# A change to a kernel

A Trainium2 kernel in Tile for eight cores. Each change is traced through the code before it is run; then its result is given, and at the end why.

## The inputs

From the reference program:

~~~python
D_MODEL = 1024
BATCH = 1
SEQ = 512
DEPTH = 2
H_ATTN = 8
D_ATTN = 64
ATTN_QK = H_ATTN * 2 * D_ATTN
ATTN_V = H_ATTN * 2 * D_ATTN
Q_BLOCK = 128
N_BUCKETS = 32
MAX_DISTANCE = 128
H_MLSTM = 4
DK_MLSTM = 128
DV_MLSTM = 256
MLSTM_QK = H_MLSTM * DK_MLSTM
MLSTM_V = H_MLSTM * DV_MLSTM
N_MLSTM_GATES = 4
CONV_WIDTH = 3
MLSTM_CHUNK = 64
D_FF = ((8 * D_MODEL // 3 + 255) // 256) * 256
EPS = 1e-6
SPLIT_SIZES = (ATTN_QK, ATTN_QK, ATTN_V, MLSTM_QK, MLSTM_QK, MLSTM_V, MLSTM_V,
               N_MLSTM_GATES * H_MLSTM, D_MODEL, D_MODEL)
D_IN = 2 * ATTN_QK + ATTN_V + 2 * MLSTM_QK + 2 * MLSTM_V + N_MLSTM_GATES * H_MLSTM + 2 * D_MODEL
kernel_name = 'hybrid_diffattn_mlstm_encoder'
_drawn_inputs = setup_float32
def setup_float32(seed: int = 0) -> dict:
    key = jax.random.key(0)
    ks = jax.random.split(key, 24)
    nrm = jax.random.normal
    D = D_MODEL
    def gain(k, n):
        return 1.0 + 0.05 * nrm(k, (DEPTH, n), jnp.float32)
    ib = 0.1 * nrm(ks[13], (DEPTH, 2, H_MLSTM), jnp.float32)
    fb = jnp.linspace(3.0, 6.0, H_MLSTM, dtype=jnp.float32) + 0.1 * nrm(ks[14], (DEPTH, 2, H_MLSTM), jnp.float32)
    return {
        'x': nrm(ks[0], (BATCH, SEQ, D), jnp.float32),
        'rel_bias': 0.5 * nrm(ks[1], (N_BUCKETS, H_ATTN), jnp.float32),
        'ln_mix_pre': gain(ks[2], D),
        'ln_mix_post': gain(ks[3], D),
        'ln_ffn_pre': gain(ks[4], D),
        'ln_ffn_post': gain(ks[5], D),
        'w_in': nrm(ks[6], (DEPTH, D, D_IN), jnp.float32) * D ** -0.5,
        'lambda_q1': 0.1 * nrm(ks[7], (DEPTH, D_ATTN), jnp.float32),
        'lambda_k1': 0.1 * nrm(ks[8], (DEPTH, D_ATTN), jnp.float32),
        'lambda_q2': 0.1 * nrm(ks[9], (DEPTH, D_ATTN), jnp.float32),
        'lambda_k2': 0.1 * nrm(ks[10], (DEPTH, D_ATTN), jnp.float32),
        'attn_subln': gain(ks[11], 2 * D_ATTN),
        'mlstm_conv': nrm(ks[12], (DEPTH, CONV_WIDTH, 2 * MLSTM_QK), jnp.float32) * CONV_WIDTH ** -0.5,
        'mlstm_gate_bias': jnp.concatenate([ib, fb], axis=1),
        'mlstm_norm': gain(ks[15], MLSTM_V),
        'w_branch_attn': nrm(ks[16], (DEPTH, ATTN_V, D), jnp.float32) * ATTN_V ** -0.5,
        'w_branch_mlstm': nrm(ks[17], (DEPTH, MLSTM_V, D), jnp.float32) * MLSTM_V ** -0.5,
        'w_out': nrm(ks[18], (DEPTH, D, D), jnp.float32) * D ** -0.5,
        'w_gate_up': nrm(ks[19], (DEPTH, D, 2 * D_FF), jnp.float32) * D ** -0.5,
        'w_down': nrm(ks[20], (DEPTH, D_FF, D), jnp.float32) * D_FF ** -0.5,
    }
def setup_float32(seed=0):
    import zlib
    import numpy as np
    out = dict(_drawn_inputs(seed))
    spreads = {}
    factors = {'lambda_q2': 3.392}
    for name, (base, spread) in spreads.items():
        noise = np.random.default_rng([zlib.crc32(name.encode()), seed]).standard_normal(out[name].shape)
        drawn = base * np.exp(spread * noise) if base else spread * noise
        out[name] = __import__('jax').numpy.asarray(drawn.astype(out[name].dtype))
    for name, factor in factors.items():
        out[name] = (out[name] * factor).astype(out[name].dtype)
    return out
def setup_inputs():
    return {k: jnp.asarray(v).astype(jnp.bfloat16) for k, v in setup_float32(0).items()}
~~~

## The kernel

This version passes the check below. Parts that the changes do not touch are left out, as marked.

~~~python
import math
from contextlib import nullcontext
import numpy as np
import ml_dtypes
import concourse.bass as bass
from concourse import mybir
BF = mybir.dt.bfloat16
F32 = mybir.dt.float32
I32 = mybir.dt.int32
ALU = mybir.AluOpType
ACT = mybir.ActivationFunctionType
CORES = ("core_a", "core_b", "hbm")
GROUPS = [list(range(8))]
DEPTH = 2
NH = 2
HT = 256
TOK = 32
# ... lines 18 to 36 left out
def kernel(tc, ins, outs):
# ... lines 38 to 61 left out
    with (
        tc.sbuf_pool(name="const", bufs=1) as cp,
        tc.sbuf_pool(name="wts", bufs=1) as wp,
        tc.sbuf_pool(name="act", bufs=1) as ap_,
# ... lines 66 to 69 left out
    ):
        xr = ap_.tile([64, 1024], BF, name="xr")
        for hf in range(NH):
            nc.sync.dma_start(out=xr[hf * 32 : hf * 32 + 32, :], in_=ins["x"][0, bass.ds(pid_s * TOK + hf * HT, TOK), :])
        LN = ("ln_mix_pre", "ln_mix_post", "ln_ffn_pre", "ln_ffn_post")
# ... lines 75 to 85 left out
        def alloc_in(l):
            w = {}
            for nm in ("aq", "ak", "mq", "mk"):
# ... lines 89 to 103 left out
        def load_qk(l, w, names):
            src = {"aq": win(l, 0), "ak": win(l, 1024), "mq": win(l, 3072, hd), "mk": win(l, 3584, hd)}
            for nm in names:
                nc.sync.dma_start(out=w[nm][:], in_=src[nm])
        def alloc_mix(l, w):
            for nm in ("ga", "gm", "bra", "brm"):
                w[nm] = wp.tile([128, 8, 128], BF, name=f"w_{nm}{l}", tag=f"w_{nm}")
            w["out"] = wp.tile([128, 1024], BF, name=f"w_out{l}", tag="w_out")
        def load_mix(l, w, names):
            src = {
                "ga": win(l, 6160), "gm": win(l, 7184),
# ... lines 115 to 118 left out
            for nm in names:
                nc.sync.dma_start(out=w[nm][:], in_=src[nm])
# ... lines 121 to 129 left out
        def holds(w, names, src):
            for nm in names:
                if nm == "out":
                    spots = [w[nm][0:1, 0:1]]
                else:
                    at = {"tok": (0, 128, 256), "gu": (0, 352)}.get(nm, (0,))
                    spots = [w[nm][0:1, 0, c : c + 1] for c in at]
                    if nm == "dn":
                        spots.append(w[nm][0:1, 2, 0:1])
                for spot in spots:
                    nc.gpsimd.tensor_copy(spot, src)
        W = [alloc_in(0), alloc_in(1) if False else None]
        load_tok(0, W[0])
        for n_, nm in enumerate(LN[1:]):
            nc.scalar.dma_start(out=vecs_r[n_ * 16 : n_ * 16 + 16, :], in_=ins[nm][:, :].rearrange("l (k p) -> (l k) p", p=128))
        nc.scalar.dma_start(out=vecs_r[60:62, :], in_=ins["mlstm_norm"][:, :])
        nc.scalar.dma_start(out=vecs_r[62:64, :], in_=ins["attn_subln"][:, :])
        conv_in = ins["mlstm_conv"].rearrange("l t c -> (l t) c")
        nc.sync.dma_start(out=vecs_r[48:54, :], in_=conv_in[:, bass.ds(hd * 128, 128)])
        nc.sync.dma_start(out=vecs_r[54:60, :], in_=conv_in[:, bass.ds(hd * 128 + 512, 128)])
        gbr = cp.tile([1, DEPTH * 4], BF, name="gbr")
        nc.scalar.dma_start(out=gbr[:], in_=ins["mlstm_gate_bias"][:, :, :].rearrange("l g o -> o (l g)"))
        rb = cp.tile([32, 1], BF, name="rb")
        nc.scalar.dma_start(out=rb[:], in_=ins["rel_bias"][:, :])
        onehot = cp.tile([32, 1024], BF, name="onehot")
        nc.scalar.dma_start(out=onehot[:], in_=c_oh[:, :])
        cf = cp.tile([128, 4, 128], F32, name="cf")
        ident = cf[:, 0, :]
        ones_f = cf[:, 3, :]
        lamr = cp.tile([1, 4, DEPTH * 64], BF, name="lamr")
        for n_, nm in enumerate(("lambda_q1", "lambda_k1", "lambda_q2", "lambda_k2")):
            nc.scalar.dma_start(out=lamr[:, n_, :], in_=ins[nm][:, :].rearrange("(o l) d -> o (l d)", o=1))
        ones_b = cp.tile([128, 128], BF, name="ones_b")
        nc.vector.memset(ones_b[:], 1.0)
        mean_b = cp.tile([128, 128], BF, name="mean_b")
        nc.vector.memset(mean_b[:], 1.0 / 1024)
        one = cp.tile([128, 1], F32, name="one")
        nc.vector.memset(one[:], 1.0)
        onesr = cp.tile([1, 128], F32, name="onesr")
        nc.vector.memset(onesr[:], 1.0)
        epsr = cp.tile([1, TOK], F32, name="epsr")
        nc.vector.memset(epsr[:], EPS)
        xT = [ap_.tile([128, 8, TOK], F32, name=f"xT{hf}") for hf in range(NH)]
        vec0 = cp.tile([128, 16], F32, name="vec0")
        vecs = cp.tile([128, 64], F32, name="vecs")
        def gvec(nm, l):
            n_ = LN.index(nm)
            return vec0[:, l * 8 : l * 8 + 8] if n_ == 0 else vecs[:, (2 * n_ - 2 + l) * 8 : (2 * n_ - 2 + l) * 8 + 8]
        def rsqrt_of(dst, m, n, tag):
            P = dst.shape[0]
            y = wk.tile([P, n], F32, name=f"rs_y{tag}")
            t = wk.tile([P, n], F32, name=f"rs_t{tag}")
            nc.vector.tensor_scalar(y[:].bitcast(I32), m.bitcast(I32), -0.5, float(0x5F370000), op0=ALU.mult, op1=ALU.add)
            nc.vector.scalar_tensor_tensor(t[:], y[:], 0.6155076480504195, y[:], op0=ALU.mult, op1=ALU.mult)
            nc.vector.tensor_tensor(t[:], t[:], m, op=ALU.mult)
            nc.vector.scalar_tensor_tensor(t[:], t[:], -2.0450783982827136, t[:], op0=ALU.add, op1=ALU.mult)
            nc.vector.scalar_tensor_tensor(dst, t[:], 1.8799081414701022, y[:], op0=ALU.add, op1=ALU.mult)
        def rsqrt(dst, src, scale, n, tag):
            m = wk.tile([dst.shape[0], n], F32, name=f"rs_m{tag}")
            nc.vector.tensor_scalar(m[:], src, scale, EPS, op0=ALU.mult, op1=ALU.add)
            rsqrt_of(dst, m[:], n, tag)
        def bc_t(ap2):
            return ap2.unsqueeze(2).to_broadcast([128, 8, TOK])
        def bc_k(ap2):
            return ap2.unsqueeze(1).to_broadcast([128, 8, TOK])
        def normed(src3, g, dst, hook=None):
            sq = wk.tile([128, 8, TOK], BF, name="nsq")
            nc.vector.tensor_tensor(sq[:], src3, src3, op=ALU.mult)
            ps = pav.tile([128, TOK], F32, name="av")
            nc.tensor.matmul(ps[:], onesr[:], epsr[:], start=True, stop=False)
            for k in range(8):
                nc.tensor.matmul(ps[:], mean_b[:], sq[:, k, :], start=False, stop=(k == 7))
            t = wk.tile([128, 8, TOK], F32, name="pn")
            nc.vector.tensor_tensor(t[:], src3, bc_t(g), op=ALU.mult)
            if hook is not None:
                hook()
            r = wk.tile([128, TOK], F32, name="nr")
            rsqrt_of(r[:], ps[:], TOK, "n")
            nc.vector.tensor_tensor(dst, t[:], bc_k(r[:]), op=ALU.mult)
        def post_norm(yT, hf, g, padded=None):
            t = wk.tile([128, 8, TOK], F32, name="pn2")
            normed(yT[:], g, t[:])
            if padded is None:
                nc.vector.tensor_tensor(xT[hf][:], xT[hf][:], t[:], op=ALU.add)
            else:
                z = padded[:]
# ... lines 216 to 224 stand in the diff
                waits = []
                for (d, x), recv in zip(pairs, cc.sems):
                    inc = cc.remote_dma_broadcast_einops(d, x, remote_sem=recv, repeat="R p f -> S p R f")
                    waits.append((cc, recv, inc, d))
            def wait():
# ... lines 230 to 239 stand in the diff
                (recv,) = cc.sems
                inc = cc.remote_dma_broadcast_einops(
                    dst, src.rearrange("p m (s t) -> p m s t", s=8), remote_sem=recv,
# ... lines 243 to 255 stand in the diff
            v0ps = psc.tile([128, 16], BF, name="s")
            xtp = psc.tile([128, 8, 64], BF, name="s")
            for k in range(8):
                nc.tensor.transpose(xtp[:, k, :], xr[:, k * 128 : (k + 1) * 128], IDB[0:64, 0:64])
            nc.tensor.transpose(v0ps[:], vec0_r[:], IDB[0:16, 0:16])
# ... lines 261 to 271 stand in the diff
            rest = ("aq", "ak", "brm", "bra", "ga", "gm", "out", "gu", "dn")
            holds(W[0], rest, cur[1][0:1, 0, 0, 0:1])
            load_qk(0, W[0], ("aq", "ak"))
            nc.sync.dma_start(out=cf[:], in_=c_f[:, :, :])
            fix_gates(W[0])
            vps = psc.tile([128, 64], BF, name="s")
            nc.tensor.transpose(vps[:], vecs_r[:], IDB[0:64, 0:64])
            nc.vector.tensor_copy(vecs[:], vps[:])
        xz = []
        for hf in range(NH):
            t = cp.tile([128, 8, 128], BF, name=f"xz{hf}")
            nc.gpsimd.memset(t[:], 0.0)
            xz.append(t)
        zi = cp.tile([128, 4, 33], F32, name="zi")
        nc.vector.memset(zi[:], 0.0)
        ex = cp.tile([128, 2, 4], F32, name="ex")
        nc.vector.memset(ex[:], 0.0)
        M = cp.tile([33, 512], BF, name="M")
        nc.vector.memset(M[:], 0.0)
        vM = cp.tile([128, 4, 129], BF, name="vM")
        nc.vector.memset(vM[:, :, 128:129], 1.0)
        raws = []
        for nm in ("mqp", "mkp"):
            t = cp.tile([128, 514], BF, name=nm)
            nc.vector.memset(t[:, 0:1], 0.0)
            nc.vector.memset(t[:, 513:514], 0.0)
            raws.append(t)
        def inproj(l):
            w = W[l]
            a = dict(
                qT=ap_.tile([128, 512], BF, name="qT"), kT=ap_.tile([128, 512], BF, name="kT"),
                vA=ap_.tile([128, 4, 128], BF, name="vA"), sgo=ap_.tile([128, 4, 132], F32, name="sgo"),
                G=ap_.tile([128, 4, 4], F32, name="G"),
                tga=ap_.tile([128, 512], BF, name="tga"), tgm=ap_.tile([128, 512], BF, name="tgm"),
            )
            def copy(on_act, dst, src):
                if on_act:
                    nc.scalar.activation(dst, src, ACT.Copy)
                else:
                    nc.vector.tensor_copy(dst, src)
            def proj_steps(nm, hf, ps):
                def step(k):
                    return lambda: nc.tensor.matmul(
                        ps, w[nm][:, k, :], flat(cur[hf])[:, :, k], start=(k == 0), stop=(k == 7)
                    )
                return [step(k) for k in range(8)]
            def projT(nm, hf):
                ps = pp.tile([128, HT], F32, name="pp")[:]
                for step in proj_steps(nm, hf, ps):
                    step()
                return ps
            def tok_steps(b, ps):
                hf, b2 = divmod(b, 2)
                def step(k):
                    def go():
                        lhs = flat(cur[hf])[:, b2 * 128 : b2 * 128 + 128, k]
                        nc.tensor.matmul(ps, lhs, w["tok"][:, k, 0 : ps.shape[1]], start=(k == 0), stop=(k == 7))
                        if k == 0 and hf == 0:
                            nc.tensor.matmul(
                                ps[:, 384:388], ones_b[0:1, :], gbr[:, 4 * l : 4 * l + 4], start=False, stop=False,
                                skip_group_check=True,
                            )
                    return go
                return [step(k) for k in range(8)]
            def tok_evac(b, ps, on_act):
                if b < 2:
                    copy(True, a["G"][:, b, :], ps[:, 384:388])
                nc.scalar.activation(a["sgo"][:, b, 0 : ps.shape[1] - 256], ps[:, 256:], ACT.Tanh, scale=0.5)
                copy(on_act, vM[:, b, 0:128], ps[:, 128:256])
                copy(on_act, a["vA"][:, b, :], ps[:, 0:128])
            def tok(b):
# ... lines 343 to 346 left out
            def raw(n_, hf):
                copy(True, raws[n_][:, 1 + hf * HT : 1 + (hf + 1) * HT], projT(("mq", "mk")[n_], hf))
            def qk_evac(nm, hf, ps, on_act):
                copy(on_act, a["qT" if nm == "aq" else "kT"][:, hf * HT : (hf + 1) * HT], ps)
            def aq(hf):
                qk_evac("aq", hf, projT("aq", hf), True)
            def ak(hf):
                qk_evac("ak", hf, projT("ak", hf), True)
            def gates0():
                ps = pav.tile([128, 2, 4], F32, name="av")
                for b2 in range(2):
                    for k in range(8):
                        lhs = flat(cur[1])[:, b2 * 128 : b2 * 128 + 128, k]
# ... lines 360 to 380 left out
            a["qm"] = ap_.tile([128, 512], BF, name="qm")
            a["km"] = ap_.tile([128, 512], BF, name="km")
            def conv(n_, hf):
# ... lines 384 to 391 left out
                dst = (a["qm"], a["km"])[n_]
                def silu():
                    nc.vector.scalar_tensor_tensor(
                        dst[:, lo:hi], th[:, 0 : hi - lo], 1.0, c[:], op0=ALU.add, op1=ALU.mult
                    )
                return silu
            def gates_out(hf, which):
                sl = slice(hf * HT, (hf + 1) * HT)
                nm, dst = (("ga", a["tga"]), ("gm", a["tgm"]))[which]
                nc.scalar.activation(dst[:, sl], projT(nm, hf), ACT.Tanh, scale=0.5)
# ... lines 402 to 407 left out
            def gates3():
                F = a["F"]
                a_c = ap_.tile([128, 2, 4], F32, name="a_c")
                Fs = ap_.tile([128, 2, 4], F32, name="Fs")
# ... lines 412 to 419 left out
            a.update(gates0=gates0, gates_out=gates_out, gates1=gates1, gates2=gates2, gates3=gates3, conv=conv, projT=projT, tok=tok, raw=raw, aq=aq, ak=ak, log_gates=log_gates)
# ... lines 421 to 434 left out
        with tc.manual_schedule(**ordered):
# ... lines 436 to 457 left out
            load_mix(0, W[0], ("ga", "gm", "brm", "bra", "out"))
            load_ffn(0, W[0])
# ... lines 460 to 463 left out
            A["aq"](0)
            A["ak"](0)
# ... lines 466 to 489 left out
        for l in range(DEPTH):
            w = W[l]
            nxt = l + 1 < DEPTH
# ... lines 493 to 496 left out
            def att_mm(qb, pool, name):
                NMX[qb] = []
                for c in range(2):
# ... lines 500 to 504 left out
                    NMX[qb].append(s)
            def att_max(qb):
                P[qb] = ap_.tile([128, 2, 512], BF, name=f"p{qb}")
# ... lines 508 to 522 left out
            def att_t(qb):
                p, sm = P[qb], SM[qb]
                rr = ap_.tile([128, 2], F32, name=f"rr{qb}")
# ... lines 526 to 552 left out
            aG = [ap_.tile([128, 8, HT], BF, name=f"aG{hf}") for hf in range(NH)]
            def att_piece(hf):
                ors = wk.tile([128, 2], F32, name="ors")
                rsqrt(ors[:], OSS[hf][:], 1.0 / 128, 2, "o")
                tp2 = pp.tile([128, 2, 128], BF, name="pp")
                for b2 in range(2):
                    o, rr = O[hf * 2 + b2]
                    an = wk.tile([128, 128], BF, name="an")
                    nc.vector.tensor_scalar(an[:], o[:], rr[:, 0:1], ors[:, b2 : b2 + 1], op0=ALU.mult, op1=ALU.mult)
                    nc.tensor.transpose(tp2[:, b2, :], an[:], IDB)
                aT = wk.tile([128, HT], BF, name="aT")
                nc.scalar.activation(
                    aT[:], tp2[:].rearrange("p a b -> p (a b)"), ACT.Copy, scale=subln[:, l : l + 1]
                )
                return aG[hf][:], aT[:]
            order = tc.manual_schedule(**ordered)
            order.__enter__()
# ... lines 570 to 576 left out
            S = {}
            for silu in A["silu"]:
                silu()
            for jb in (1, 2, 0, 3):
                pool, name = (pav, "av") if jb == 3 else (psc, "s")
                S[jb] = pool.tile([128, 512], F32, name=name)
            def scores(jb):
                nc.tensor.matmul(S[jb][:], km[:, jb * 128 : (jb + 1) * 128], qm[:], start=True, stop=True)
# ... lines 585 to 587 left out
            fl = ap_.tile([128, 2, 4], F32, name="fl")
            def max_rows(d):
                nc.tensor.matmul(mb[d][:], ones_b[32 * d : 32 * d + 1, :], M[32 * d : 32 * d + 1, :], start=True, stop=True)
            def mask(d, jb):
                nc.tensor.matmul(
                    mb[d][:, jb * 128 : jb * 128 + 128], IDB, maskt[:, d, :], start=False, stop=True, skip_group_check=True
                )
            WT = {}
            def span(d, jb):
                return slice(jb * 128, 512) if d == 0 else slice(0, jb * 128 + 128)
            def weights_exp(d, jb):
                WT[d] = wk.tile([128, 512], F32, name=f"wt{d}")
                full = span(d, jb)
                nc.scalar.activation(WT[d][:, full], mb[d][:, full], ACT.Exp, scale=-1.0, bias=a_c[:, d, jb : jb + 1])
            def weights_mul(d, jb):
                full = span(d, jb)
                wst = ap_.tile([128, 512], BF, name=f"ws{d}{jb}")
                nc.vector.scalar_tensor_tensor(
                    wst[:, full], S[jb][:, full], 0.25 * 128 ** -0.5, WT[d][:, full], op0=ALU.mult, op1=ALU.mult
                )
                ws[d][jb] = wst
            gates_out = A["gates_out"]
            late = pav.tile([128, 512], F32, name="av")
            tok2 = late[:, 0:384]
            qk1 = [late[:, 0:HT], late[:, HT : 2 * HT]]
            fill = A["tok_steps"](2, tok2) + A["tok_steps"](3, spare[:, 0:384])
            fill += A["proj_steps"]("aq", 1, qk1[0]) + A["proj_steps"]("ak", 1, qk1[1])
            fill = iter(fill)
            def filler(n):
                for _ in range(n):
                    next(fill)()
            max_rows(0)
            mask(0, 0)
            filler(6)
            weights_exp(0, 0)
            max_rows(1)
            mask(1, 3)
            scores(0)
            scores(3)
            weights_exp(1, 3)
            weights_mul(0, 0)
            mask(0, 1)
            filler(2)
            scores(1)
            scores(2)
            weights_exp(0, 1)
            A["tok_evac"](2, tok2, False)
            weights_mul(1, 3)
            mask(1, 2)
            filler(4)
            weights_exp(1, 2)
            weights_mul(0, 1)
            mask(0, 2)
            filler(4)
            weights_exp(0, 2)
            weights_mul(1, 2)
            mask(1, 1)
            cps = spare[:, 384:512].bitcast(BF).rearrange("p (b c) -> p b c", b=4)
            for b in range(4):
                nc.tensor.transpose(cps[:, b, 0:33], M[:, b * 128 : (b + 1) * 128], IDB[0:33, 0:33])
            filler(4)
            weights_exp(1, 1)
            weights_mul(0, 2)
            mask(0, 3)
            filler(4)
            weights_exp(0, 3)
            A["tok_evac"](3, spare[:, 0:384], False)
            A["qk_evac"]("aq", 1, qk1[0], True)
            weights_mul(1, 1)
            mask(1, 0)
            filler(8)
            weights_exp(1, 0)
            nc.vector.tensor_tensor(fl[:], cps[:, :, 0:33:32].rearrange("p b d -> p d b"), Fs[:], op=ALU.add)
            weights_mul(0, 3)
# ... lines 662 to 667 stand in the diff
            den2 = wk.tile([128, 4, 2], F32, name="den2")
            AV = [None] * 4
            for ib, pool, name in ((3, pp, "pp"), (0, pav, "av"), (2, pp, "pp"), (1, pav, "av")):
                av = pool.tile([128, 2, 129], F32, name=name)
                isl = slice(ib * 128, ib * 128 + 128)
                for d in range(2):
                    js = list(range(0, ib + 1)) if d == 0 else list(range(3, ib - 1, -1))
                    for n_, jb in enumerate(js):
                        nc.tensor.matmul(
                            av[:, d, :], ws[d][jb][:, isl], vM[:, jb, :], start=(n_ == 0), stop=(n_ == len(js) - 1)
                        )
                AV[ib] = av
            att_mm(0, psc, "s")
            GT = {}
            def gate_mm(nm, hf, pool, name):
                ps = pool.tile([128, HT], F32, name=name)
                for step in A["proj_steps"](nm, hf, ps[:]):
                    step()
                GT[nm, hf] = ps
            def gate_tanh(nm, hf):
                dst = tga if nm == "ga" else tgm
                nc.scalar.activation(dst[:, hf * HT : (hf + 1) * HT], GT[nm, hf][:], ACT.Tanh, scale=0.5)
            gate_mm("ga", 0, pp, "pp")
            gate_mm("gm", 0, pav, "av")
            order4 = (3, 0, 2, 1)
            hts, hus = [None] * 4, [None] * 4
            for pr in (order4[0:2], order4[2:4]):
                dcol = {ib: AV[ib][:, :, 128:129].rearrange("p a b -> p (a b)") for ib in pr}
                for ib in pr:
                    nc.vector.scalar_tensor_tensor(den2[:, ib, :], dcol[ib], -1.0, fl[:, :, ib], op0=ALU.mult, op1=ALU.max)
                for ib in pr:
                    nc.vector.tensor_tensor(den[:, ib, :], den2[:, ib, :], dcol[ib], op=ALU.max)
                for ib in pr:
                    nc.vector.reciprocal(den[:, ib, :], den[:, ib, :])
                for ib in pr:
                    hts[ib] = ap_.tile([128, 128], F32, name=f"ht{ib}")
                    nc.scalar.activation(hts[ib][:], AV[ib][:, 0, 0:128], ACT.Copy, scale=den[:, ib, 0:1])
            for ib in order4:
                hu = ap_.tile([128, 128], F32, name=f"hu{ib}")
                nc.vector.scalar_tensor_tensor(
                    hu[:], AV[ib][:, 1, 0:128], den[:, ib, 1:2], hts[ib][:], op0=ALU.mult, op1=ALU.add
                )
# ... lines 710 to 717 stand in the diff
            att_mm(1, psc, "s")
            gate_mm("ga", 1, pav, "av")
            att_mm(2, pp, "pp")
# ... lines 721 to 736 stand in the diff
            att_t(0)
            att_t(1)
            att_v(0)
            wait_ss()
            pair = wk.tile([128, 1, 4], F32, name="pair")
            nc.vector.scalar_tensor_tensor(
                pair[:], ssG[:, bass.ds(hd_v * 2, 1), :], EPS, ssG[:, bass.ds(hd_v * 2 + 1, 1), :],
                op0=ALU.add, op1=ALU.add,
            )
            hrs = wk.tile([128, 4], F32, name="hrs")
            rsqrt_of(hrs[:], pair[:, 0, :], 4, "h")
            att_v(1)
            mT = wk.tile([128, NH, HT], BF, name="mT")
            hn = wk.tile([128, 4, 128], BF, name="hn")
            def mix_m(hf):
                pm_ = pp.tile([128, HT], F32, name="pp")
                for k in range(8):
                    nc.tensor.matmul(pm_[:], w["brm"][:, k, :], mG[hf][:, k, :], start=(k == 0), stop=(k == 7))
                return pm_
            def mix_a(hf):
                pa_ = pp.tile([128, HT], F32, name="pp")
                for k in range(8):
                    nc.tensor.matmul(pa_[:], w["bra"][:, k, :], aG[hf][:, k, :], start=(k == 0), stop=(k == 7))
                return pa_
            def m_piece(hf):
                tp2 = pp.tile([128, 2, 128], BF, name="pp")
                for b in (hf * 2, hf * 2 + 1):
                    nc.vector.tensor_scalar(hn[:, b, :], hm[:, b, :], hrs[:, b : b + 1], None, op0=ALU.mult)
                    nc.tensor.transpose(tp2[:, b % 2, :], hn[:, b, :], IDB)
                nc.scalar.activation(
                    mT[:, hf, :], tp2[:].rearrange("p a b -> p (a b)"), ACT.Copy, scale=mnorm[:, l : l + 1]
                )
                return mG[hf][:], mT[:, hf, :]
            wait_m0 = send(*m_piece(0))
            warm(4, psc, "s")
            att_max(2)
# ... lines 773 to 779 stand in the diff
            pm_ = mix_m(0)
            att_v(2)
            wait_a0()
            def evac_part(dst, ps, m2, act_only=False):
                if act_only or m2 % 2 == 0:
                    nc.scalar.activation(dst, ps, ACT.Copy, scale=0.5)
                else:
                    nc.vector.tensor_scalar(dst, ps, 0.5, None, op0=ALU.mult)
            def mix_merge(hf, pa_, pm_):
                sl = slice(hf * HT, (hf + 1) * HT)
                t1 = wk.tile([128, HT], F32, name="mg1")
                t2 = wk.tile([128, HT], F32, name="mg2")
                mg = wk.tile([128, HT], BF, name="mg")
                nc.vector.scalar_tensor_tensor(t2[:], tgm[:, sl], 1.0, pm_[:], op0=ALU.add, op1=ALU.mult)
                nc.vector.scalar_tensor_tensor(t1[:], tga[:, sl], 1.0, pa_[:], op0=ALU.add, op1=ALU.mult)
# ... lines 795 to 810 stand in the diff
                act = ACTS[hf]
                for m in ms:
                    n_ = 128 if m < 2 else 96
                    pg = pp.tile([128, HT], F32, name="pp")
                    pu = pp.tile([128, HT], F32, name="pp")
                    for off, ps in ((0, pg), (352, pu)):
                        for k in range(8):
                            nc.tensor.matmul(
                                ps[0:n_, :], w["gu"][:, k, off + m * 128 : off + m * 128 + n_], flat(hG)[:, :, k],
                                start=(k == 0), stop=(k == 7),
                            )
                    th = wk.tile([128, HT], BF, name="ffth")
                    t1 = wk.tile([128, HT], F32, name="fft1")
                    nc.scalar.activation(th[0:n_, :], pg[0:n_, :], ACT.Tanh, scale=0.5)
                    nc.vector.scalar_tensor_tensor(
                        t1[0:n_, :], th[0:n_, :], 1.0, pg[0:n_, :], op0=ALU.add, op1=ALU.mult
                    )
# ... lines 828 to 836 stand in the diff
                        mm = m2 * 2 + m
                        for k in range(3):
                            n_ = 128 if k < 2 else 96
                            nc.tensor.matmul(
# ... lines 841 to 893 stand in the diff
                    for q in range(4):
                        nc.tensor.matmul(
                            ops_[:, c * 128 : c * 128 + 128], xz[hf][:, 2 * q + c, :], IDB, start=(q == 0), stop=(q == 3)
# ... lines 897 to 925 stand in the diff
                A["aq"](0)
                A["ak"](0)
                log_set()
                warm(3)
                g1()
                rest = ("brm", "bra", "out", "gu", "dn")
                holds(W[l + 1], rest, cur[1][0:1, 0, 0, 0:1])
                load_mix(l + 1, W[l + 1], ("brm", "bra", "out"))
# ... lines 934 to 945 stand in the diff
            order.__exit__(None, None, None)
~~~

## The check

Each version is built for the chip and then run in the instruction-level simulator with its race detector on. The run must end, and the outputs must be finite and agree with the reference within bounds. A version can fail by a data race, a semaphore race, a deadlock, NaN or inf, wrong values, a read of memory that it has not written, or a refusal by the build. The simulator fills memory that was never written with NaN and refuses most reads of bytes that still belong to an earlier tile. Tile gives a tile its slot at its first write; tiles of one tag take their slots in the order in which the code first writes them, while other ready work may be reordered; a deadlock over slots is found when the kernel is built.

## Change 1, to the kernel above

~~~diff
--- before.py
+++ after.py
@@ -216,9 +216,9 @@
                 dst = bass.AP(tensor=z.tensor, offset=z.offset, ap=[list(z.ap[0]), [257, 4], [128, 2], [4, TOK]])
                 x4, t4 = (v[:].rearrange("p (q c) t -> p q c t", c=2) for v in (xT[hf], t))
                 nc.vector.tensor_tensor(dst, x4, t4, op=ALU.add)
-        def pre_norm(hf, g):
+        def pre_norm(hf, g, hook=None):
             ho = wk.tile([128, TOK, 8], BF, name="hown")
-            normed(xT[hf][:], g, ho[:].rearrange("p t k -> p k t"))
+            normed(xT[hf][:], g, ho[:].rearrange("p t k -> p k t"), hook)
             return ho
         def gather_start(*pairs, stream=None):
             with tc.collective(replica_groups=GROUPS, shared_outs=[d for d, _ in pairs], sems=len(pairs), stream=stream) as cc:
@@ -230,10 +230,21 @@
                 for cc, recv, inc, d in waits:
                     cc.wait_inc(recv, inc, acquire=[d])
             return wait
-        def gather_h(hf, ho, name):
-            t = ap_.tile([128, 8, TOK, 8], BF, name=name, tag=f"hG{hf}")
-            return t, gather_start((t[:].rearrange("p r t k -> p r (t k)"), ho[:].rearrange("p t k -> p (t k)")))
-        def rs_start(dst, src, hf):
+        class Exchange:
+            def __init__(self, outs_, stream):
+                self.block = tc.collective(replica_groups=GROUPS, shared_outs=outs_, sems=len(outs_), stream=stream)
+                self.cc = self.block.__enter__()
+                self.sems = iter(self.cc.sems)
+            def gather(self, dst, src):
+                recv = next(self.sems)
+                inc = self.cc.remote_dma_broadcast_einops(dst, src, remote_sem=recv, repeat="R p f -> S p R f")
+                return lambda: self.cc.wait_inc(recv, inc, acquire=[dst])
+            def gather_h(self, t, ho):
+                return self.gather(t[:].rearrange("p r t k -> p r (t k)"), ho[:].rearrange("p t k -> p (t k)"))
+            def close(self):
+                self.block.__exit__(None, None, None)
+        def rs_start(hf):
+            dst, src = yT[hf][:], part[hf][:]
             with tc.collective(
                 replica_groups=GROUPS, shared_outs=[dst], shared_ins=[src], sems=1, stream=f"rs{hf}"
             ) as cc:
@@ -243,13 +254,18 @@
                     reduce="R p m S t -> S p m t", op=ALU.add,
                 )
             return lambda: cc.wait_inc(recv, inc, acquire=[dst], acquire_for_writing=[src])
+        def flat2(t):
+            return t[:].rearrange("p r t k -> p r (t k)")
+        def gather_h(t, ho):
+            return gather_start((flat2(t), ho[:].rearrange("p t k -> p (t k)")))
+        def h_tile(name, hf):
+            return ap_.tile([128, 8, TOK, 8], BF, name=f"{name}{hf}", tag=f"{name}{hf}")
         def warm(n, pool=pav, name="av"):
             ps = pool.tile([128, 512], F32, name=name)
             for _ in range(n):
                 nc.tensor.matmul(ps[:], IDB, tbias[:, 0:512], start=True, stop=True)
         def flat(t):
             return t[:].rearrange("p r t k -> p (r t) k")
-        cur = [None, None]
         alloc_mix(0, W[0])
         alloc_ffn(0, W[0])
         with tc.manual_schedule(**ordered):
@@ -261,11 +277,14 @@
             nc.vector.tensor_copy(xT[0][:], xtp[:, :, 0:32])
             nc.vector.tensor_copy(vec0[:], v0ps[:])
             ho = pre_norm(0, gvec("ln_mix_pre", 0))
-            cur[0], wait0 = gather_h(0, ho, "hG0_0")
+            cur = [h_tile("hG", hf) for hf in range(NH)]
+            start = Exchange([t[:].rearrange("p r t k -> p r (t k)") for t in cur], None)
+            wait0 = start.gather_h(cur[0], ho)
             nc.vector.tensor_copy(xT[1][:], xtp[:, :, 32:64])
             ho = pre_norm(1, gvec("ln_mix_pre", 0))
+            wait1 = start.gather_h(cur[1], ho)
+            start.close()
             wait0()
-            cur[1], wait1 = gather_h(1, ho, "hG0_1")
             holds(W[0], ("mq", "mk"), cur[0][0:1, 0, 0, 0:1])
             load_qk(0, W[0], ("mq", "mk"))
             wait1()
@@ -662,6 +681,13 @@
             weights_mul(1, 0)
             A["qk_evac"]("ak", 1, qk1[1], True)
             nc.scalar.activation(fl[:], fl[:], ACT.Exp, scale=-1.0)
+            ssG = ap_.tile([128, 8, 4], F32, name="ssG")
+            mG = [ap_.tile([128, 8, HT], BF, name=f"mG{hf}") for hf in range(NH)]
+            hG2 = [h_tile("hH", hf) for hf in range(NH)]
+            part = [ap_.tile([128, 8, HT], BF, name=f"part{hf}") for hf in range(NH)]
+            yT = [ap_.tile([128, 8, TOK], BF, name=f"yT{hf}") for hf in range(NH)]
+            mixes = Exchange([ssG[:], mG[0][:], aG[0][:], mG[1][:]], "m")
+            send = mixes.gather
             hm = ap_.tile([128, 4, 128], BF, name="hm")
             hss = ap_.tile([128, 4], F32, name="hss")
             den = wk.tile([128, 4, 2], F32, name="den")
@@ -710,8 +736,7 @@
                 hj = wk.tile([128, 128], BF, name="oj")
                 nc.scalar.activation(hj[:], hu[:], ACT.Square, scale=1.0 / 16, accum_out=hss[:, ib : ib + 1])
                 hus[ib] = hu
-            ssG = ap_.tile([128, 8, 4], F32, name="ssG")
-            wait_ss = gather_start((ssG[:], hss[:]))
+            wait_ss = send(ssG[:], hss[:])
             gate_tanh("ga", 0)
             att_max(0)
             gate_tanh("gm", 0)
@@ -721,16 +746,6 @@
             gate_mm("gm", 1, psc, "s")
             for ib in range(4):
                 nc.vector.scalar_tensor_tensor(hm[:, ib, :], sgo[:, ib, 0:128], 1.0, hus[ib][:], op0=ALU.add, op1=ALU.mult)
-            mG = [ap_.tile([128, 8, HT], BF, name=f"mG{hf}") for hf in range(NH)]
-            exchange = tc.collective(
-                replica_groups=GROUPS, shared_outs=[mG[0][:], aG[0][:], mG[1][:]], sems=3, stream="m"
-            )
-            cc = exchange.__enter__()
-            recvs = iter(cc.sems)
-            def send(dst, src):
-                recv = next(recvs)
-                inc = cc.remote_dma_broadcast_einops(dst, src, remote_sem=recv, repeat="R p f -> S p R f")
-                return lambda: cc.wait_inc(recv, inc, acquire=[dst])
             att_max(1)
             gate_tanh("ga", 1)
             gate_tanh("gm", 1)
@@ -773,7 +788,7 @@
             wait_a0 = send(*att_piece(0))
             att_mm(3, psc, "s")
             wait_m1 = send(*m_piece(1))
-            exchange.__exit__(None, None, None)
+            mixes.close()
             att_t(2)
             att_max(3)
             wait_m0()
@@ -795,16 +810,14 @@
                 nc.vector.tensor_tensor(mg[:], t1[:], t2[:], op=ALU.add)
                 return mg
             def mix_out(hf, mg):
-                part = ap_.tile([128, 8, HT], BF, name=f"part{hf}")
                 for m2 in range(4):
                     ps = pp.tile([128, 2, HT], F32, name="pp")
                     for m in range(2):
                         mm = m2 * 2 + m
                         nc.tensor.matmul(ps[:, m, :], w["out"][:, mm * 128 : (mm + 1) * 128], mg[:], start=True, stop=True)
-                    evac_part(part[:, m2 * 2 : m2 * 2 + 2, :], ps[:], m2)
-                yT = ap_.tile([128, 8, TOK], BF, name=f"yT{hf}")
-                return yT, rs_start(yT[:], part[:], hf)
-            ACTS, PART = {}, {}
+                    evac_part(part[hf][:, m2 * 2 : m2 * 2 + 2, :], ps[:], m2, hf == 1)
+                return rs_start(hf)
+            ACTS = {}
             def ffn_up(hf, hG, ms):
                 if 0 in ms:
                     ACTS[hf] = wk.tile([128, 3, HT], BF, name="ffact")
@@ -828,9 +841,6 @@
                     nc.vector.tensor_tensor(act[0:n_, m, :], t1[0:n_, :], pu[0:n_, :], op=ALU.mult)
             def ffn_down(hf, ms):
                 act = ACTS[hf]
-                if 0 in ms:
-                    PART[hf] = ap_.tile([128, 8, HT], BF, name=f"part{hf}")
-                part = PART[hf]
                 for m2 in ms:
                     ps = pp.tile([128, 2, HT], F32, name="pp")
                     for m in range(2):
@@ -841,53 +851,55 @@
                                 ps[:, m, :], w["dn"][0:n_, k, mm * 128 : (mm + 1) * 128], act[0:n_, k, :],
                                 start=(k == 0), stop=(k == 2),
                             )
-                    evac_part(part[:, m2 * 2 : m2 * 2 + 2, :], ps[:], m2, hf == 1)
+                    evac_part(part[hf][:, m2 * 2 : m2 * 2 + 2, :], ps[:], m2, hf == 1)
                 if 3 in ms:
-                    yT = ap_.tile([128, 8, TOK], BF, name=f"yT{hf}")
-                    return yT, rs_start(yT[:], part[:], hf)
-            hG2 = [None, None]
+                    return rs_start(hf)
             pa_ = mix_a(0)
             att_t(3)
             mg = mix_merge(0, pa_, pm_)
             att_v(3)
-            y0, w0 = mix_out(0, mg)
-            wait_a1 = gather_start(att_piece(1), stream="m")
+            w0 = mix_out(0, mg)
+            mixes = Exchange([aG[1][:], flat2(hG2[0])], None)
+            wait_a1 = mixes.gather(*att_piece(1))
             wait_m1()
             pm_ = mix_m(1)
+            warm(6)
+            w0()
+            post_norm(yT[0], 0, gvec("ln_mix_post", l))
             wait_a1()
-            w0()
-            y1, w1 = mix_out(1, mix_merge(1, mix_a(1), pm_))
-            post_norm(y0, 0, gvec("ln_mix_post", l))
-            warm(5)
-            ho = pre_norm(0, gvec("ln_ffn_pre", l))
-            warm(5)
-            hG2[0], g0 = gather_h(0, ho, f"hG2_{l}0")
+            pa_ = mix_a(1)
+            mgs = []
+            ho = pre_norm(0, gvec("ln_ffn_pre", l), lambda: mgs.append(mix_merge(1, pa_, pm_)))
+            g0 = mixes.gather_h(hG2[0], ho)
+            mixes.close()
+            w1 = mix_out(1, mgs[0])
+            g0()
             w1()
-            g0()
             if nxt:
                 W[l + 1] = alloc_in(l + 1)
                 holds(W[l + 1], ("g16", "tok"), hG2[0][0:1, 0, 0, 0:1])
                 load_tok(l + 1, W[l + 1])
-            post_norm(y1, 1, gvec("ln_mix_post", l))
-            warm(4)
+            ffn_up(0, hG2[0], (0,))
+            post_norm(yT[1], 1, gvec("ln_mix_post", l))
             ho = pre_norm(1, gvec("ln_ffn_pre", l))
-            hG2[1], g1 = gather_h(1, ho, f"hG2_{l}1")
-            ffn_up(0, hG2[0], (0, 1, 2))
+            g1 = gather_h(hG2[1], ho)
+            ffn_up(0, hG2[0], (1, 2))
             g1()
+            hN = [h_tile("hG" if nxt else "oG", hf) for hf in range(NH)]
             if nxt:
                 holds(W[l + 1], ("mq",), hG2[1][0:1, 0, 0, 0:1])
                 load_qk(l + 1, W[l + 1], ("mq",))
-            y0, w0 = ffn_down(0, (0, 1, 2, 3))
+            w0 = ffn_down(0, (0, 1, 2, 3))
             ffn_up(1, hG2[1], (0, 1, 2))
             w0()
             if nxt:
                 fix_gates(W[l + 1])
                 alloc_mix(l + 1, W[l + 1])
                 alloc_ffn(l + 1, W[l + 1])
-                holds(W[l + 1], ("mk", "aq", "ak", "ga", "gm"), y0[0:1, 0, 0:1])
+                holds(W[l + 1], ("mk", "aq", "ak", "ga", "gm"), yT[0][0:1, 0, 0:1])
                 load_qk(l + 1, W[l + 1], ("mk", "aq", "ak"))
                 load_mix(l + 1, W[l + 1], ("ga", "gm"))
-            post_norm(y0, 0, gvec("ln_ffn_post", l), None if nxt else xz[0])
+            post_norm(yT[0], 0, gvec("ln_ffn_post", l), None if nxt else xz[0])
             def last(hf):
                 ops_ = psc.tile([128, 256], F32, name="s")
                 for c in range(2):
@@ -897,29 +909,30 @@
                         )
                 oo = wk.tile([128, 256], BF, name="oo")
                 nc.vector.tensor_copy(oo[:], ops_[:])
-                oG = ap_.tile([128, 8, 256], BF, name=f"oG{hf}")
-                return oG, gather_start((oG[:], oo[:]))
+                oG = hN[hf][:].rearrange("p r t k -> p r (t k)")
+                return oG, gather_start((oG, oo[:]))
             def store(hf, oG):
                 nc.sync.dma_start(
                     out=out[0, hf * HT : (hf + 1) * HT, :].rearrange("(r t) (q f) -> (t q) r f", t=TOK, q=4),
-                    in_=oG[:],
+                    in_=oG,
                 )
             ffn_down(1, (0, 1))
             if nxt:
                 ho = pre_norm(0, gvec("ln_mix_pre", l + 1))
             if nxt:
-                cur[0], g0 = gather_h(0, ho, f"hG0_{l + 1}0")
-                y1, w1 = ffn_down(1, (2, 3))
+                cur = hN
+                g0 = gather_h(cur[0], ho)
+                w1 = ffn_down(1, (2, 3))
                 g0()
                 w1()
                 A = inproj(l + 1)
                 warm(9)
                 A["tok"](0)
-                post_norm(y1, 1, gvec("ln_ffn_post", l))
+                post_norm(yT[1], 1, gvec("ln_ffn_post", l))
                 A["tok"](1)
                 A["raw"](0, 0)
                 ho = pre_norm(1, gvec("ln_mix_pre", l + 1))
-                cur[1], g1 = gather_h(1, ho, f"hG0_{l + 1}1")
+                g1 = gather_h(cur[1], ho)
                 A["raw"](1, 0)
                 A["conv"](0, 0)()
                 A["conv"](1, 0)()
@@ -934,12 +947,12 @@
                 load_ffn(l + 1, W[l + 1])
                 second_half()
             else:
-                y1, w1 = ffn_down(1, (2, 3))
+                w1 = ffn_down(1, (2, 3))
                 oG0, g0 = last(0)
                 w1()
                 g0()
                 store(0, oG0)
-                post_norm(y1, 1, gvec("ln_ffn_post", l), xz[1])
+                post_norm(yT[1], 1, gvec("ln_ffn_post", l), xz[1])
                 oG1, g1 = last(1)
                 g1()
                 store(1, oG1)
~~~

### Trace

1. The diff, hunk by hunk.
- `pre_norm` gains `hook`, passed to `normed`.
- `Exchange` opens a collective by hand, hands out `cc.sems` in turn, and closes later. `rs_start(hf)` takes `yT[hf]` and `part[hf]` from the enclosing scope.
- `h_tile` allocates `[128, 8, TOK, 8]` BF under tags `hG0/1`, `hH0/1`, `oG0/1`.
- Start: one two-semaphore block for both halves of `cur`; `wait0` moves behind the close.
- Layer: `ssG`, `mG`, `hG2`, `part`, `yT` are allocated earlier; the `"m"` exchange now also carries `ssG` (four semaphores) and opens earlier.
- `mix_out` and `ffn_down` share one `part[hf]` and one `yT[hf]` per layer; half 1 of `mix_out` evacuates on ScalarE only.
- Second exchange: `aG[1]` and `hG2[0]`, default stream. `mix_merge(1)` becomes a hook; `ffn_up(0)` is split into (0,) and (1, 2).
- End: `hN` replaces `cur` or serves as `oG`; `cur = hN`.

2. Semaphore hand-out. Start: outs are `cur[0]`, `cur[1]`; the calls are `gather_h(cur[0])`, `gather_h(cur[1])`: 2 of 2. The `"m"` block: outs `ssG, mG[0], aG[0], mG[1]`; the calls are `send(ssG[:], hss[:])`, `send(*m_piece(0))`, `send(*att_piece(0))`, `send(*m_piece(1))`: 4 of 4, in the same order. Second block: `aG[1]` by `mixes.gather(*att_piece(1))`, then `hG2[0]` by `mixes.gather_h`: 2 of 2. Each returned lambda captures its own `recv`, `inc` and `dst`, and `send` stays bound to the first object after `mixes` is rebound.

3. Can two exchanges on one stream mix their increments? Default stream in code order: start, with `wait0` and `wait1` before the loop's blocks; second exchange, with `wait_a1()` and `g0()` before `gather_h(hG2[1], ho)`; its `g1()` before `gather_h(cur[0], ho)`; that `g0()` before `gather_h(cur[1], ho)`; its `g1()` before layer 1. In layer 1, `last(0)` is waited by `g0()` before `last(1)`. Stream `"m"` has all four waits (`wait_ss`, `wait_m0`, `wait_a0`, `wait_m1`) inside its layer. `rs0`: `w0()` follows the mix send before `ffn_down(0, ...)`; `rs1` likewise with `w1()`. No stream reopens with a wait of its own outstanding in the printed code.

4. Does a wait inside an open block close a cycle? `wait_ss()` stands before `mixes.close()`, and `m_piece` needs `hrs`, computed from `ssG`. If a send left the core only at the close, this would hang. The `ssG` send is issued by `send(ssG[:], hss[:])` itself, whose operand `hss` is complete after the `hu` loop; it needs nothing from `hrs`. The later `m_piece` sends need `ssG`, not the reverse. The removed code also issued its sends in the open block long before `exchange.__exit__`. In the second block, `wait_a1()` needs only the `aG[1]` send, already issued; the `hG2[0]` send needs `ho`, from `post_norm(yT[0], ...)`, which needs `w0()`, begun before the block opened. The order is the same on all eight cores. The printed dependences form no cycle; the body of the collective's exit is not printed.

5. Shared `part[0]`, run by hand in layer 0. `mix_out(0)` writes slices 0:2, 2:4, 4:6, 6:8; `rs_start(0)` lets the exchange read it; `w0()` executes `acquire_for_writing=[src]`; then `ffn_down(0, (0, 1, 2, 3))` overwrites it. `part[1]`: `mix_out(1)`, `w1()`, then `ffn_down(1, (0, 1))` and `(2, 3)`. Every rewrite stands behind the acquire for writing. Layer 1's tiles, of the same names, are first written in its `mix_out`, after layer 0's second `w0()` and `w1()`.

6. Shared `yT[hf]`. Mix result: `w0()`, then `post_norm(yT[0], 0, gvec("ln_mix_post", l))`. The second scatter into it begins at the end of `ffn_down(0)`, with `yT[0]` declared in `shared_outs`, so the earlier read is a tracked access ahead of it. `yT[1]`: read by `post_norm(yT[1], 1, ...)` before `ffn_down(1, (2, 3))`. The `holds` read `yT[0][0:1, 0, 0:1]` follows the second `w0()` and is in range for `[128, 8, 32]`.

7. Does rebinding `cur` expose an unwritten tile? From `cur = hN`, `cur[1]` is the new, empty tile, where formerly the old one stayed until its gather. Calls before `gather_h(cur[1], ho)`: `tok(0)` and `tok(1)`, where `divmod(b, 2)` gives half 0 for b = 0 and 1; `raw(0, 0)`, half 0. The first printed half-1 read there is `holds(..., cur[1][0:1, 0, 0, 0:1])`, after `g1()`. Part of `tok` and `inproj` is left out. The `fill` steps of the old layer were all consumed: counts 6+2+4+4+4+4+8 = 32 = 8+8+8+8. The old `gate_mm` reads of `cur[1]` ran in the layer's first half. Nested functions see the new binding, since both lie in `kernel`'s scope.

8. Slots. `hH` no longer shares a tag with `cur`. In layer 1, `hH0` was last read by layer 0's `ffn_up(0, hG2[0], (1, 2))`; `hH1` by `ffn_up(1, ...)`. Both precede the new first writes. `hN` reuses `hG` after its old readers. The early `"m"` open needs layer 0's `mG` and `aG[0]` free; `mix_m` and `mix_a` consumed them. No first write waits on something behind itself. Added space is two tags of 8*32*8*2 = 4096 bytes, 8192 per partition; the total cannot be formed from the printed lines. `oG` keeps its former 4096 bytes per half.

9. The hook. `normed` writes `sq`, accumulates in a `pav` bank, computes `t`, then runs `mix_merge(1, pa_, pm_)`. That reads two `pp` banks and writes `mg1`, `mg2`, `mg`; it takes no `pav` slot. `pa_` and `pm_` need two `pp` slots; no other `pp` tile is first written between `mix_m(1)` and the merge, since `warm` and `normed` use `pav`. `mgs[0]` is filled before `mix_out(1, mgs[0])`. `mix_a(1)` stands after `wait_a1()` and `mix_m(1)` after `wait_m1()`.

10. `ffn_up` split: the 0 in `(0,)` creates `ACTS[0]`; `(1, 2)` fetches the same tile; `ffn_down(0)` reads slices 0, 1 and 2 after both. For m = 2, 96 rows are written and k = 2 reads 96. `hG2[0]` is read only after `g0()`.

11. New operands: `evac_part(..., hf == 1)` uses a ScalarE Copy from fp32 PSUM to a bf16 SBUF tile, which the Trainium skill's PSUM page allows, since ScalarE may read PSUM. `oG` is the `[128, 8, 256]` view of `hN[hf]`, matching `oo` of `[128, 256]` times eight; `store` takes the AP directly. At the start, `holds` with `cur[0]` follows `wait0()`, and the `cur[1]` read follows `wait1()`.

12. Weighing. No printed access reads ahead of its wait, and semaphores match sends. The riskiest new access is `ffn_down` overwriting `part[hf]`, closed by `acquire_for_writing=[src]` in the lambda called as `w0()` or `w1()`. What remains is the wait within an open block and the unseen space total; neither shows a fault in the code. The forecast is that the version passes.

Verdict before the run: it passes the check (chance of passing: 75 in 100).

### Result

The version passed the check.

## Why change 1 passed

A near version failed with a data race:

~~~text
concourse.bass_interp.WorkerRaceCondition: Worker process crashed during simulation: 1 (exit code 1), 2 (exit code 1), 3 (exit code 1), 5 (exit code 1), 6 (exit code 1), 7 (exit code 1), 8 (exit code 1)
Worker 1 raised bass_rust.RaceCondition: Multi-core race on part0_638: prior op issued by core 0, current op issued by core 6 (detected on core 0)
READ(part0_638) without proper synchronization with prior op WRITE(part0_638) which is core 0 Activation instruction #86, but this READ is only synchronized with core 0 Activation instructions through #78.
[cut]
~~~

From that version to this one (the hunks that bear on the fault; 8 others are left out):

~~~diff
--- before.py
+++ after.py
@@ -232,8 +232,6 @@
             return wait
         class Exchange:
-            def __init__(self, outs_, ins_, stream):
-                self.block = tc.collective(
-                    replica_groups=GROUPS, shared_outs=outs_, shared_ins=ins_, sems=len(outs_), stream=stream
-                )
+            def __init__(self, outs_, stream):
+                self.block = tc.collective(replica_groups=GROUPS, shared_outs=outs_, sems=len(outs_), stream=stream)
                 self.cc = self.block.__enter__()
                 self.sems = iter(self.cc.sems)
@@ -242,15 +240,23 @@
                 inc = self.cc.remote_dma_broadcast_einops(dst, src, remote_sem=recv, repeat="R p f -> S p R f")
                 return lambda: self.cc.wait_inc(recv, inc, acquire=[dst])
-            def reduce(self, dst, src):
-                recv = next(self.sems)
-                inc = self.cc.remote_dma_broadcast_einops(
-                    dst, src.rearrange("p m (s t) -> p m s t", s=8), remote_sem=recv,
-                    reduce="R p m S t -> S p m t", op=ALU.add,
-                )
-                return lambda: self.cc.wait_inc(recv, inc, acquire=[dst], acquire_for_writing=[src])
             def gather_h(self, t, ho):
                 return self.gather(t[:].rearrange("p r t k -> p r (t k)"), ho[:].rearrange("p t k -> p (t k)"))
             def close(self):
                 self.block.__exit__(None, None, None)
+        def rs_start(hf):
+            dst, src = yT[hf][:], part[hf][:]
+            with tc.collective(
+                replica_groups=GROUPS, shared_outs=[dst], shared_ins=[src], sems=1, stream=f"rs{hf}"
+            ) as cc:
+                (recv,) = cc.sems
+                inc = cc.remote_dma_broadcast_einops(
+                    dst, src.rearrange("p m (s t) -> p m s t", s=8), remote_sem=recv,
+                    reduce="R p m S t -> S p m t", op=ALU.add,
+                )
+            return lambda: cc.wait_inc(recv, inc, acquire=[dst], acquire_for_writing=[src])
+        def flat2(t):
+            return t[:].rearrange("p r t k -> p r (t k)")
+        def gather_h(t, ho):
+            return gather_start((flat2(t), ho[:].rearrange("p t k -> p (t k)")))
         def h_tile(name, hf):
             return ap_.tile([128, 8, TOK, 8], BF, name=f"{name}{hf}", tag=f"{name}{hf}")
@@ -681,9 +687,5 @@
             part = [ap_.tile([128, 8, HT], BF, name=f"part{hf}") for hf in range(NH)]
             yT = [ap_.tile([128, 8, TOK], BF, name=f"yT{hf}") for hf in range(NH)]
-            mixes = Exchange(
-                [ssG[:], mG[0][:], aG[0][:], mG[1][:], yT[0][:], aG[1][:], hG2[0][:].rearrange("p r t k -> p r (t k)"), yT[1][:],
-                 hG2[1][:].rearrange("p r t k -> p r (t k)")],
-                [part[0][:], part[1][:]], "m",
-            )
+            mixes = Exchange([ssG[:], mG[0][:], aG[0][:], mG[1][:]], "m")
             send = mixes.gather
             hm = ap_.tile([128, 4, 128], BF, name="hm")
@@ -814,5 +817,5 @@
                         nc.tensor.matmul(ps[:, m, :], w["out"][:, mm * 128 : (mm + 1) * 128], mg[:], start=True, stop=True)
                     evac_part(part[hf][:, m2 * 2 : m2 * 2 + 2, :], ps[:], m2, hf == 1)
-                return mixes.reduce(yT[hf][:], part[hf][:])
+                return rs_start(hf)
             ACTS = {}
             def ffn_up(hf, hG, ms):
@@ -851,5 +854,5 @@
                     evac_part(part[hf][:, m2 * 2 : m2 * 2 + 2, :], ps[:], m2, hf == 1)
                 if 3 in ms:
-                    return ffns.reduce(yT[hf][:], part[hf][:])
+                    return rs_start(hf)
             pa_ = mix_a(0)
             att_t(3)
@@ -878,13 +883,8 @@
             post_norm(yT[1], 1, gvec("ln_mix_post", l))
             ho = pre_norm(1, gvec("ln_ffn_pre", l))
-            g1 = mixes.gather_h(hG2[1], ho)
-            mixes.close()
+            g1 = gather_h(hG2[1], ho)
             ffn_up(0, hG2[0], (1, 2))
             g1()
             hN = [h_tile("hG" if nxt else "oG", hf) for hf in range(NH)]
-            ffns = Exchange(
-                [t for hf in range(NH) for t in (yT[hf][:], hN[hf][:].rearrange("p r t k -> p r (t k)"))],
-                [part[0][:], part[1][:]], "f",
-            )
             if nxt:
                 holds(W[l + 1], ("mq",), hG2[1][0:1, 0, 0, 0:1])
~~~

The likeliest place to break is the reduce out of `part[hf]`. With `reduce=` each receiver pulls its slice from all eight cores' sources, so a peer may read core 0's `part[0]` only after core 0's `evac_part` writes. `mix_out` and `ffn_down` finish those writes, and only then does `return rs_start(hf)` open a one-semaphore collective with `shared_ins=[src]`. Opening it after the writes keeps them ordered before the peers' reads.

The near version declared `[part[0][:], part[1][:]]` as inputs of the long `mixes` block, opened before `hm` was allocated, and pulled later through `mixes.reduce`; `ffns` did the same for the second half.

Its message says core 6's READ of `part0_638` was synchronized with core 0's Activation instructions only through #78, while the WRITE is #86. Likely the pair is the pull after `mix_out(0)` and one of its ScalarE evacuations (`m2` of 0 or 2); the message does not name the line.

The deciding rule, drawn from the message and the differing lines, is that a shared input's readiness covers only work before its block opens; the builder's own code is not printed.

The later overwrite is a separate matter: `acquire_for_writing=[src]` orders this core's next writes behind the peers' counted reads. Gathers may share an early block because they push from sources not listed in `shared_ins`.

On a chip. No chip run of this version is shown, and a pass in the simulator leaves that open.

The trace in hindsight. The forecast was right, but its main reason covers a different risk from the one on which the near version failed. Steps 5 and 12 closed the rewrite of `part[hf]` with `acquire_for_writing=[src]`, which holds; no step asked whether peers' first pull follows the `evac_part` writes, the edge the near run lacked.

Step 5 is false in "`w0()` executes `acquire_for_writing=[src]`": `wait_inc` by default executes nothing, and this core's later writes of `src` and its later reads and writes of `dst` wait. Step 3 reads such calls in the same way: their place in the code does not show that a count has arrived. Step 4 is false in "long before `exchange.__exit__`" for one send: `wait_m1 = send(*m_piece(1))` stood directly before the exit. The recounts in steps 2, 7 and 8 hold: 2, 4 and 2 semaphores, 32 fill steps, 8192 added bytes.

Step 4's doubt about the exit, step 7's left-out `tok` lines and step 8's unformed space total are settled by the pass for the simulator and the build only.

To carry over. When a reduce is moved into a collective opened earlier, and only the opening tells peers that its source is ready, check that each `shared_ins` buffer is fully written before the block opens, as well as that it is not rewritten before the peers' reads are counted.
